# Moving one pair of layer 1 modulation (ada) units from layer 0's MLP steps into layer 1's attention schedule

A Trainium2 kernel in raw Bass, reviewed for correctness before it was run.

## The reference

~~~python
import math
import jax, jax.numpy as jnp
from jax import lax
import numpy as np
D_MODEL = 1024
BATCH = 1
SEQ = 256
DEPTH = 2
HEAD_DIM = 64
N_HEADS_A = 4
N_HEADS_B = 4
N_HEADS_C = 4
N_HEADS_D = 4
WA = N_HEADS_A * HEAD_DIM
WB = N_HEADS_B * HEAD_DIM
WC = N_HEADS_C * HEAD_DIM
WD = N_HEADS_D * HEAD_DIM
MIX_WIDTH = WA + WB + WC + WD
DIFF_HALF = HEAD_DIM // 2
Q_BLOCK = 128
MOBA_BLOCK = 256
MOBA_TOPK = 3
DSA_Q_RANK = 128
DSA_KV_RANK = 128
IDX_HEADS = 4
IDX_DIM = 64
DSA_TOPK_MAX = 256
T5_BUCKETS = 32
T5_MAX_DIST = 128
N_BIAS_HEADS = N_HEADS_A + N_HEADS_B + N_HEADS_D
D_FF = 2816
CONV_WIDTH = 3
EPS = 1e-6
NEG = -1e30
SPLIT_SIZES = (WA, WA, WA,
               WB, WB, WB,
               WC, WC, WC, N_HEADS_C, WC,
               DSA_Q_RANK, DSA_KV_RANK, IDX_DIM, IDX_HEADS)
IN_COLS = sum(SPLIT_SIZES)
kernel_name = "hybrid_parallel_heads_diff_moba_fox_dsa_convffn"
def _rms_norm(x, gain=None):
    xf = x.astype(jnp.float32)
    y = xf * lax.rsqrt(jnp.mean(xf * xf, axis=-1, keepdims=True) + EPS)
    if gain is not None:
        y = y * gain.astype(jnp.float32)
    return y.astype(x.dtype)
def _t5_bucket(dist):
    max_exact = T5_BUCKETS // 2
    d = jnp.maximum(dist, 0)
    ratio = jnp.maximum(d, 1).astype(jnp.float32) / max_exact
    large = max_exact + (jnp.log(ratio) / math.log(T5_MAX_DIST / max_exact)
                         * (T5_BUCKETS - max_exact)).astype(jnp.int32)
    large = jnp.minimum(large, T5_BUCKETS - 1)
    return jnp.where(d < max_exact, d, large)
def _sweep(block_fn, n_blocks):
    out = lax.map(block_fn, jnp.arange(n_blocks))
    nb, b, qb, h, d = out.shape
    return out.transpose(1, 0, 2, 3, 4).reshape(b, nb * qb, h, d)
def _diff_attention(q, k, v, lam, subln_gain, lambda_init, tab):
    S = v.shape[1]
    scale = DIFF_HALF ** -0.5
    kpos = jnp.arange(S)
    def block(i):
        q0 = i * Q_BLOCK
        qb = lax.dynamic_slice_in_dim(q, q0, Q_BLOCK, axis=1)
        dist = (q0 + jnp.arange(Q_BLOCK))[:, None] - kpos[None, :]
        bias = tab[:, _t5_bucket(dist)]
        logits = jnp.einsum('bqhcd,bkhcd->bchqk', qb, k).astype(jnp.float32) * scale + bias
        logits = jnp.where(dist >= 0, logits, NEG)
        p = jax.nn.softmax(logits, axis=-1)
        attn = p[:, 0] - lam * p[:, 1]
        return jnp.einsum('bhqk,bkhd->bqhd', attn.astype(v.dtype), v)
    o = _sweep(block, S // Q_BLOCK)
    return _rms_norm(o, subln_gain) * (1.0 - lambda_init)
def _moba_attention(q, k, v, tab):
    B, S, H, dh = q.shape
    scale = dh ** -0.5
    nb = -(-S // MOBA_BLOCK)
    kk = min(MOBA_TOPK, nb)
    pad = nb * MOBA_BLOCK - S
    kpad = jnp.pad(k, ((0, 0), (0, pad), (0, 0), (0, 0)))
    vpad = jnp.pad(v, ((0, 0), (0, pad), (0, 0), (0, 0)))
    kbh = kpad.reshape(B, nb, MOBA_BLOCK, H, dh).transpose(0, 3, 1, 2, 4)
    vbh = vpad.reshape(B, nb, MOBA_BLOCK, H, dh).transpose(0, 3, 1, 2, 4)
    kmean = jnp.mean(kbh.astype(jnp.float32), axis=3).astype(k.dtype)
    bi = jnp.arange(B)[:, None, None, None]
    hi = jnp.arange(H)[None, None, :, None]
    hi5 = jnp.arange(H)[None, None, :, None, None]
    blk_ids = jnp.arange(nb)
    in_blk = jnp.arange(MOBA_BLOCK)
    def block(i):
        q0 = i * Q_BLOCK
        qb = lax.dynamic_slice_in_dim(q, q0, Q_BLOCK, axis=1)
        qpos = q0 + jnp.arange(Q_BLOCK)
        cur = q0 // MOBA_BLOCK
        gate = jnp.einsum('bqhd,bhnd->bqhn', qb, kmean).astype(jnp.float32)
        gate = jnp.where(blk_ids < cur, gate, NEG)
        _, sel = lax.top_k(gate, kk)
        sel_valid = sel < cur
        ksel = kbh[bi, hi, sel]
        vsel = vbh[bi, hi, sel]
        s_sel = jnp.einsum('bqhd,bqhnkd->bqhnk', qb, ksel).astype(jnp.float32) * scale
        kpos_sel = sel[..., None] * MOBA_BLOCK + in_blk
        dist_sel = qpos[None, :, None, None, None] - kpos_sel
        s_sel = s_sel + tab[hi5, _t5_bucket(dist_sel)]
        s_sel = jnp.where(sel_valid[..., None], s_sel, NEG)
        k_own = lax.dynamic_slice_in_dim(kpad, cur * MOBA_BLOCK, MOBA_BLOCK, axis=1)
        v_own = lax.dynamic_slice_in_dim(vpad, cur * MOBA_BLOCK, MOBA_BLOCK, axis=1)
        dist_own = qpos[:, None] - (cur * MOBA_BLOCK + in_blk)[None, :]
        s_own = jnp.einsum('bqhd,bkhd->bqhk', qb, k_own).astype(jnp.float32) * scale
        s_own = s_own + tab[:, _t5_bucket(dist_own)].transpose(1, 0, 2)[None]
        s_own = jnp.where(dist_own[None, :, None, :] >= 0, s_own, NEG)
        logits = jnp.concatenate([s_sel.reshape(B, Q_BLOCK, H, kk * MOBA_BLOCK), s_own], axis=-1)
        p = jax.nn.softmax(logits, axis=-1).astype(v.dtype)
        p_sel = p[..., :kk * MOBA_BLOCK].reshape(B, Q_BLOCK, H, kk, MOBA_BLOCK)
        p_own = p[..., kk * MOBA_BLOCK:]
        return (jnp.einsum('bqhnk,bqhnkd->bqhd', p_sel, vsel)
                + jnp.einsum('bqhk,bkhd->bqhd', p_own, v_own))
    return _sweep(block, S // Q_BLOCK)
def _forgetting_attention(q, k, v, f_logit):
    S = q.shape[1]
    scale = HEAD_DIM ** -0.5
    cf = jnp.cumsum(jax.nn.log_sigmoid(f_logit.astype(jnp.float32)), axis=1).transpose(0, 2, 1)
    kpos = jnp.arange(S)
    def block(i):
        q0 = i * Q_BLOCK
        qb = lax.dynamic_slice_in_dim(q, q0, Q_BLOCK, axis=1)
        cq = lax.dynamic_slice_in_dim(cf, q0, Q_BLOCK, axis=2)
        dist = (q0 + jnp.arange(Q_BLOCK))[:, None] - kpos[None, :]
        logits = (jnp.einsum('bqhd,bkhd->bhqk', qb, k).astype(jnp.float32) * scale
                  + cq[..., None] - cf[:, :, None, :])
        logits = jnp.where(dist >= 0, logits, NEG)
        p = jax.nn.softmax(logits, axis=-1)
        return jnp.einsum('bhqk,bkhd->bqhd', p.astype(v.dtype), v)
    return _sweep(block, S // Q_BLOCK)
def _dsa_attention(q, k, v, q_idx, k_idx, w_idx, tab):
    B, S, H, dh = q.shape
    scale = dh ** -0.5
    topk = min(DSA_TOPK_MAX, S // 4)
    kpos = jnp.arange(S)
    def block(i):
        q0 = i * Q_BLOCK
        qpos = q0 + jnp.arange(Q_BLOCK)
        qb = lax.dynamic_slice_in_dim(q, q0, Q_BLOCK, axis=1)
        qi = lax.dynamic_slice_in_dim(q_idx, q0, Q_BLOCK, axis=1)
        wi = lax.dynamic_slice_in_dim(w_idx, q0, Q_BLOCK, axis=1)
        score = jnp.einsum('bqhd,bkd->bqhk', qi, k_idx).astype(jnp.float32) * IDX_DIM ** -0.5
        score = jnp.einsum('bqhk,bqh->bqk', jax.nn.relu(score), wi.astype(jnp.float32))
        score = jnp.where((qpos[:, None] >= kpos[None, :])[None], score, NEG)
        _, sel = lax.top_k(score, topk)
        valid = sel <= qpos[None, :, None]
        ksel = jax.vmap(lambda kb, ib: kb[ib])(k, sel)
        vsel = jax.vmap(lambda vb, ib: vb[ib])(v, sel)
        s = jnp.einsum('bqhd,bqkhd->bqhk', qb, ksel).astype(jnp.float32) * scale
        dist = qpos[None, :, None] - sel
        s = s + tab[:, _t5_bucket(dist)].transpose(1, 2, 0, 3)
        s = jnp.where(valid[:, :, None, :], s, NEG)
        p = jax.nn.softmax(s, axis=-1).astype(v.dtype)
        return jnp.einsum('bqhk,bqkhd->bqhd', p, vsel)
    return _sweep(block, S // Q_BLOCK)
def _causal_depthwise_conv(u, w, b):
    C = u.shape[-1]
    out = lax.conv_general_dilated(u, w[:, None, :].astype(u.dtype), window_strides=(1,),
                                   padding=[(CONV_WIDTH - 1, 0)],
                                   dimension_numbers=('NWC', 'WIO', 'NWC'),
                                   feature_group_count=C)
    return out + b
def _conv_glu_ffn(h, w_up, conv_w, conv_b, w_down):
    u = _causal_depthwise_conv(h @ w_up, conv_w, conv_b)
    gate, val = jnp.split(u, 2, axis=-1)
    return (jax.nn.silu(gate) * val) @ w_down
def setup_inputs(seed: int = 0) -> dict:
    key = jax.random.key(seed)
    ks = jax.random.split(key, 20)
    f32 = jnp.float32
    def nrm(k, shape, scale):
        return jax.random.normal(k, shape, f32) * scale
    return {
        "x": nrm(ks[0], (BATCH, SEQ, D_MODEL), 1.0),
        "c": nrm(ks[1], (BATCH, D_MODEL), 1.0),
        "w_ada": nrm(ks[2], (DEPTH, D_MODEL, 6 * D_MODEL), D_MODEL ** -0.5),
        "b_ada": nrm(ks[3], (DEPTH, 6 * D_MODEL), 0.02),
        "norm1_gain": 1.0 + nrm(ks[4], (DEPTH, D_MODEL), 0.02),
        "w_in": nrm(ks[5], (DEPTH, D_MODEL, IN_COLS), D_MODEL ** -0.5),
        "f_bias": 2.0 + nrm(ks[6], (DEPTH, N_HEADS_C), 0.5),
        "diff_lambda": nrm(ks[7], (DEPTH, 4, DIFF_HALF), 0.1),
        "diff_subln_gain": 1.0 + nrm(ks[8], (DEPTH, HEAD_DIM), 0.02),
        "w_dq_up": nrm(ks[9], (DEPTH, DSA_Q_RANK, WD), DSA_Q_RANK ** -0.5),
        "w_didx_q": nrm(ks[10], (DEPTH, DSA_Q_RANK, IDX_HEADS * IDX_DIM), DSA_Q_RANK ** -0.5),
        "w_dkv_up": nrm(ks[11], (DEPTH, DSA_KV_RANK, 2 * WD), DSA_KV_RANK ** -0.5),
        "w_out": nrm(ks[12], (DEPTH, MIX_WIDTH, D_MODEL), MIX_WIDTH ** -0.5),
        "t5_table": nrm(ks[13], (T5_BUCKETS, N_BIAS_HEADS), 0.5),
        "norm2_gain": 1.0 + nrm(ks[14], (DEPTH, D_MODEL), 0.02),
        "w_ffn_up": nrm(ks[15], (DEPTH, D_MODEL, 2 * D_FF), D_MODEL ** -0.5),
        "ffn_conv_w": nrm(ks[16], (DEPTH, CONV_WIDTH, 2 * D_FF), CONV_WIDTH ** -0.5),
        "ffn_conv_b": nrm(ks[17], (DEPTH, 2 * D_FF), 0.02),
        "w_ffn_down": nrm(ks[18], (DEPTH, D_FF, D_MODEL), D_FF ** -0.5),
        "final_gain": 1.0 + nrm(ks[19], (D_MODEL,), 0.02),
    }
def reference(x, c, w_ada, b_ada, norm1_gain, w_in, f_bias, diff_lambda, diff_subln_gain,
              w_dq_up, w_didx_q, w_dkv_up, w_out, t5_table, norm2_gain, w_ffn_up,
              ffn_conv_w, ffn_conv_b, w_ffn_down, final_gain):
    B, S, _ = x.shape
    split_points = np.cumsum(SPLIT_SIZES)[:-1].tolist()
    tab_a = t5_table[:, :N_HEADS_A].T
    tab_b = t5_table[:, N_HEADS_A:N_HEADS_A + N_HEADS_B].T
    tab_d = t5_table[:, N_HEADS_A + N_HEADS_B:].T
    cond = jax.nn.silu(c)
    def heads(t, n):
        return t.reshape(B, S, n, HEAD_DIM)
    for l in range(DEPTH):
        mod = cond @ w_ada[l] + b_ada[l]
        sh1, sc1, g1, sh2, sc2, g2 = [m[:, None, :] for m in jnp.split(mod, 6, axis=-1)]
        h = _rms_norm(x, norm1_gain[l]) * (1.0 + sc1) + sh1
        proj = h @ w_in[l]
        (qa, ka, va, qb, kb, vb, qc, kc, vc, fc, gc,
         qlat, kvlat, kidx, widx) = jnp.split(proj, split_points, axis=-1)
        lambda_init = 0.8 - 0.6 * math.exp(-0.3 * l)
        lq1, lk1, lq2, lk2 = diff_lambda[l]
        lam = jnp.exp(jnp.sum(lq1 * lk1)) - jnp.exp(jnp.sum(lq2 * lk2)) + lambda_init
        o_a = _diff_attention(qa.reshape(B, S, N_HEADS_A, 2, DIFF_HALF),
                              ka.reshape(B, S, N_HEADS_A, 2, DIFF_HALF),
                              heads(va, N_HEADS_A), lam, diff_subln_gain[l], lambda_init, tab_a)
        o_b = _moba_attention(heads(qb, N_HEADS_B), heads(kb, N_HEADS_B), heads(vb, N_HEADS_B), tab_b)
        o_c = _forgetting_attention(heads(qc, N_HEADS_C), heads(kc, N_HEADS_C), heads(vc, N_HEADS_C),
                                    fc + f_bias[l])
        o_c = o_c.reshape(B, S, WC) * jax.nn.sigmoid(gc)
        q_lat = _rms_norm(qlat)
        kv_lat = _rms_norm(kvlat)
        q_d = heads(q_lat @ w_dq_up[l], N_HEADS_D)
        q_i = (q_lat @ w_didx_q[l]).reshape(B, S, IDX_HEADS, IDX_DIM)
        k_d, v_d = jnp.split(kv_lat @ w_dkv_up[l], 2, axis=-1)
        o_d = _dsa_attention(q_d, heads(k_d, N_HEADS_D), heads(v_d, N_HEADS_D), q_i, kidx,
                             widx * IDX_HEADS ** -0.5, tab_d)
        o = jnp.concatenate([o_a.reshape(B, S, WA), o_b.reshape(B, S, WB), o_c,
                             o_d.reshape(B, S, WD)], axis=-1)
        x = x + g1 * (o @ w_out[l])
        h = _rms_norm(x, norm2_gain[l]) * (1.0 + sc2) + sh2
        x = x + g2 * _conv_glu_ffn(h, w_ffn_up[l], ffn_conv_w[l], ffn_conv_b[l], w_ffn_down[l])
    return _rms_norm(x, final_gain)
_drawn_inputs = setup_inputs
def setup_inputs(seed=0):
    import zlib
    import numpy as np
    out = dict(_drawn_inputs(seed))
    spreads = {}
    factors = {'norm1_gain': 4.199,
     'diff_lambda': 3.941,
     'diff_subln_gain': 7.942,
     'norm2_gain': 2.919,
     'ffn_conv_b': 3.515,
     'final_gain': 2.887}
    for name, (base, spread) in spreads.items():
        noise = np.random.default_rng([zlib.crc32(name.encode()), seed]).standard_normal(out[name].shape)
        drawn = base * np.exp(spread * noise) if base else spread * noise
        out[name] = __import__('jax').numpy.asarray(drawn.astype(out[name].dtype))
    for name, factor in factors.items():
        out[name] = (out[name] * factor).astype(out[name].dtype)
    return out
~~~

## The kernel before

This version passed the check below.

Parts that the change does not touch are left out, as marked.

~~~python
import math
from contextlib import ExitStack
import concourse.bass as bass
import numpy as np
from concourse import mybir
F32 = mybir.dt.float32
F32R = mybir.dt.float32r
ACT = mybir.ActivationFunctionType
ALU = mybir.AluOpType
AX = mybir.AxisListType
P = 128
EPS = 1e-6
BIG = 1e30
TAKEN = -3e38
D_MODEL, SEQ, DEPTH, D_FF = 1024, 256, 2, 2816
HEAD, HALF, HEADS = 64, 32, 4
GROUP = HEADS * HEAD
KT = D_MODEL // P
TT = SEQ // P
UC = 256
FT = D_FF // P
STEPS = FT // 2
BUCKETS, T5_MAX = 32, 128
TOPK = min(256, SEQ // 4)
REPEAT = 32
C_FC = 9 * GROUP
IN_COLS = C_FC + HEADS + GROUP + 2 * P + HEAD + HEADS
TAIL = IN_COLS - C_FC
T_GC, T_LAT = HEADS, HEADS + GROUP
T_KIDX = T_LAT + 2 * P
T_WIDX = T_KIDX + HEAD
IN_UNITS = [("tail", 512, TAIL - 512), ("tail", 256, 256), ("tail", 0, 256)]
NARROW = TAIL - 512
IN_UNITS += [(what, g, UC) for g in range(3) for what in "qkv"]
NI = len(IN_UNITS)
NO = D_MODEL // UC
PER_LAYER = NI + NO + 3 * STEPS
RAW = 3
MAPS = [(0, h, c) for h in range(4) for c in range(2)] + [(g, h, 0) for g in (1, 3, 2) for h in range(4)]
TURNS = [0, 1, 3, 2]
OUT_K = [k for g in TURNS for k in (2 * g, 2 * g + 1)]
NM = len(MAPS)
SCALE = [HALF ** -0.5, HEAD ** -0.5, HEAD ** -0.5, HEAD ** -0.5]
V_BADA, V_N1, V_N2, V_CB = 0, 48, 56, 64
V_W0, V_W1 = 128, 128 + 2 * FT
V_W2, V_FIN = 256, 256 + 2 * FT
VROWS = [64 + 2 * FT, 4 * FT, 2 * FT + KT]
def bucket_rows():
    y = np.arange(384)
    dist = SEQ - 1 - y
    exact = BUCKETS // 2
    d = np.maximum(dist, 0)
    ratio = np.maximum(d, 1).astype(np.float32) / np.float32(exact)
    large = exact + (np.log(ratio) / np.float32(math.log(T5_MAX / exact)) * np.float32(BUCKETS - exact)).astype(np.int32)
    bucket = np.where(d < exact, d, np.minimum(large, BUCKETS - 1))
    rows = np.zeros((BUCKETS + 1, 384), np.float32)
    rows[bucket, y] = dist >= 0
    rows[BUCKETS] = dist < 0
    return rows
NA = 6 * D_MODEL // UC
SETUP_ADA = NA // 3
PAIR_TO = NA - 4
PAIR_FROM = [SETUP_ADA, PAIR_TO]
GAP_PAIRS = {1: [(0, PAIR_TO), (0, PAIR_TO + 2)], 2: [(1, PAIR_TO - 4), (1, PAIR_TO - 2)],
             3: [(1, PAIR_TO), (1, PAIR_TO + 2)]}
GAP_BANKS = {1: (5, 6), 2: (3, 2), 3: (5, 6)}
GAP_BANK = {p: b for n in GAP_PAIRS for p, b in zip(GAP_PAIRS[n], GAP_BANKS[n])}
MLP_STEPS = [tuple(range(1, 9)), ()]
LAG = 2
def mlp_ada(l, j):
    if j not in MLP_STEPS[l]:
        return []
    first = 2 * MLP_STEPS[l].index(j)
    return [("ada", l + 1, u) for u in (first, first + 1)]
def gap_units(n):
    return [("ada", l, u + half) for l, u in GAP_PAIRS.get(n, []) for half in range(2)]
def pair_units(l, u):
    return (u // 2, u // 2 + SETUP_ADA // 2) if l == 0 and u < SETUP_ADA else (u, u + 1)
def direct_units():
    units = [("ada", 0, u) for first in range(0, SETUP_ADA, 2) for u in pair_units(0, first)]
    for l in range(DEPTH):
        for e in layer_schedule(l):
            if e[0] == "latents":
                units.append(("dsa", l, 0))
            elif e[0] == "pair":
                units += [("ada", e[1], e[2]), ("ada", e[1], e[2] + 1)]
        units += gap_units(2 * l + 1)
        for j in range(STEPS):
            units += mlp_ada(l, j)
        units += gap_units(2 * l + 2)
    return units
def layer_schedule(l):
    s = []
    pairs = [("pair", l, u) for u in range(PAIR_FROM[l], PAIR_TO, 2)]
    late = list(pairs)
    gap = GAP_PAIRS.get(2 * l, [])
    choose = [("choose", r) for r in range(TOPK // 8)]
    scored, turned = [], []
    at = [0]
    def values(ms):
        for m in ms:
            s.append(("values", m))
            if m % 4 == 3:
                s.append(("heads", m // 4))
            if m == 7:
                s.append(("subln", 0))
            if m == 9:
                s.append(("subln_end", 0))
    def maps(n):
        nonlocal scored, turned
        s.extend(("probs", m) for m in scored)
        values(turned)
        turned = scored
        scored = list(range(at[0], min(at[0] + n, NM)))
        at[0] += len(scored)
        if scored:
            s.append(("scores", scored[0]))
        for m in scored:
            s.append(("softmax", m))
    def split(i):
        s.extend([("split_hi", i), ("split_lo", i)])
    def choice():
        s.append(choose.pop(0))
    def pair():
        if late:
            s.append(late[0])
    def pair_turn():
        if late:
            s.append(("pair_turn",) + late.pop(0)[1:])
    if l == 0:
        s += [("unit", 0, 6, KT), ("evac", 0), ("split_hi", 3), ("unit", 1, 6, KT), ("evac", 1), ("unit", 2, 6, KT),
              ("evac", 2), ("narrow", 0), ("split_lo", 3), ("latents_norm", 0), ("split_hi", 4), ("split_lo", 4),
              ("forget", 0), ("unit", 3, 0, KT), ("evac", 3), ("latents", 0), ("split_hi", 5), ("split_lo", 5)]
    else:
        for k in range(KT):
            s += [("unit", 0, k, k + 1), ("unit", 1, k, k + 1)]
        s += [("evac", 0), ("evac", 1), ("narrow", 0)]
        s += [("split_hi", 3), ("latents_norm", 0), ("split_lo", 3), ("unit", 2, 0, 4)]
        s += [("pair_turn",) + p for p in gap[0:1]]
        s += [("unit", 2, 4, KT), ("evac", 2), ("latents", 0)]
        s += [("pair_turn",) + p for p in gap[1:2]]
        s += [("split_hi", 4), ("split_lo", 4)]
        s += [("split_hi", 5), ("split_lo", 5), ("forget", 0)]
        s += [("unit", 3, 0, KT), ("evac", 3), ("latents_up", 0)]
    def first_half(i):
        s.append(("unit", i, 0, KT // 2))
    def second_half(i):
        s.extend([("unit", i, KT // 2, KT), ("evac", i)])
    if l:
        split(6)
    first_half(4)
    if l == 0:
        s.append(("latents_up", 0))
        split(6)
    second_half(4)
    s += [("index", 0), ("index", 1), ("forget_up", 0), ("index", 2), ("index", 3)]
    split(7)
    first_half(5)
    maps(2)
    second_half(5)
    s.append(("split_hi", 8))
    maps(2)
    s.append(("split_lo", 8))
    choice()
    first_half(6)
    pair()
    choice()
    second_half(6)
    pair_turn()
    s.append(("split_hi", 9))
    maps(2)
    s.append(("split_lo", 9))
    choice()
    first_half(7)
    if l == 0:
        pair()
    maps(2)
    choice()
    second_half(7)
    if l == 0:
        pair_turn()
    s.append(("split_hi", 10))
    maps(2)
    s.append(("split_lo", 10))
    choice()
    first_half(8)
    pair()
    choice()
    second_half(8)
    pair_turn()
    s.append(("split_hi", 11))
    maps(2)
    s.append(("split_lo", 11))
    choice()
    choice()
    first_half(9)
    pair()
    second_half(9)
    pair_turn()
    s.append(("split_hi", NI))
    maps(2)
    s.append(("split_lo", NI))
    first_half(10)
    if l == 0:
        pair()
    maps(2)
    second_half(10)
    if l == 0:
        pair_turn()
    s.append(("split_hi", NI + 1))
    maps(2)
    s.append(("split_lo", NI + 1))
    first_half(11)
    maps(2)
    s.append(("turn", 0))
    second_half(11)
    s.append(("split_hi", NI + 2))
    s += [("probs", m) for m in scored]
    s += [("unit", NI, 0, 2), ("turn", 1), ("split_lo", NI + 2)]
    values(turned)
    s += [("unit", NI + 1, 0, 2), ("turn", 2)]
    values(scored)
    pair()
    s += [("unit", NI, 2, 4), ("unit", NI + 1, 2, 4)]
    pair_turn()
    s += [("unit", NI, 4, 6), ("turn", 3), ("unit", NI + 1, 4, 6), ("unit", NI + 2, 0, 3)]
    assert not late and not choose and at[0] == NM
    for i, k0 in ((NI, 6), (NI + 1, 6), (NI + 2, 3), (NI + 3, 0)):
        s.append(("unit", i, k0, KT))
        if i + RAW < NI + NO + 2:
            s.append(("split_hi", i + RAW))
        s.append(("resid", i - NI))
        if i + RAW < NI + NO + 2:
            s.append(("split_lo", i + RAW))
    s.append(("mean", NO - 1))
    return s
def trunk(nc, x, c, w_ada, b_ada, norm1_gain, w_in, f_bias, diff_lambda, diff_subln_gain, w_dq_up,
          w_didx_q, w_dkv_up, w_out, t5_table, norm2_gain, w_ffn_up, ffn_conv_w, ffn_conv_b,
          w_ffn_down, final_gain, buckets, out):
    DIRECT = direct_units()
    DSLOTS = 4
    direct_at = {u: a for a, u in enumerate(DIRECT)}
    schedules = [layer_schedule(l) for l in range(DEPTH)]
    lam_init = [0.8 - 0.6 * math.exp(-0.3 * l) for l in range(DEPTH)]
    with ExitStack() as ctx:
        def sb(name, shape, dt=F32):
            return ctx.enter_context(nc.sbuf_tensor(name, shape, dt))
        def sem(name):
            return ctx.enter_context(nc.semaphore(name))
        bank = [ctx.enter_context(nc.psum_tensor(f"bank{i}", [P, 512], F32)) for i in range(8)]
        raw = [sb(f"raw{i}", [P, KT * UC]) for i in range(RAW)]
        w_hi = [sb(f"w_hi{i}", [P, KT * UC], F32R) for i in range(RAW)]
        w_lo = [sb(f"w_lo{i}", [P, KT * UC], F32R) for i in range(RAW)]
        direct = [sb(f"direct{i}", [P, KT * UC]) for i in range(DSLOTS)]
        xT = sb("xT", [P, KT, SEQ])
        act_hi = sb("act_hi", [P, KT, SEQ], F32R)
        act_lo = sb("act_lo", [P, KT, SEQ], F32R)
        mlp_hi = sb("mlp_hi", [P, 2, SEQ], F32R)
        mlp_lo = sb("mlp_lo", [P, 2, SEQ], F32R)
        qkT = sb("qkT", [P, 4, 2, 2, SEQ])
        qiT = sb("qiT", [P, 2, SEQ])
        kiT = sb("kiT", [P, SEQ])
        v_sb = sb("v_sb", [P, 4, TT, GROUP])
        tail = sb("tail", [P, TT, TAIL])
        bias = sb("bias", [P, 3 * HEADS, SEQ])
        own_bias = sb("own_bias", [P, HEADS, 3, P])
        chosen_bias = sb("chosen_bias", [P, HEADS, 3, P])
        work = sb("work", [P, 6 * 384])
        heads_out = sb("heads_out", [P, 4, TT, GROUP])
        vec = sb("vec", [P, DEPTH, 384])
        mod = sb("mod", [P, DEPTH, 48])
        amp = sb("amp", [P, 2, KT])
        cond = sb("cond", [P, KT, 32])
        ada_row = sb("ada_row", [P, 512])
        ident = sb("ident", [P, P])
        mean_w = sb("mean_w", [P, 1])
        ones = sb("ones", [P, P])
        minus_half = sb("minus_half", [P, TT])
        root = sb("root", [P, TT])
        upto = sb("upto", [P, SEQ])
        one = sb("one", [P, 1])
        lam_in = sb("lam_in", [P, DEPTH, 4, HALF])
        lam_pr = sb("lam_pr", [P, DEPTH * 2, HALF])
        lam_ex = sb("lam_ex", [P, DEPTH * 2])
        nlam = sb("nlam", [P, DEPTH])
        gain64 = sb("gain64", [P, DEPTH, HEAD])
        fb = sb("fb", [P, DEPTH, HEADS])
        tab = sb("tab", [BUCKETS + 1, 3 * HEADS])
        lat_ss = sb("lat_ss", [P, 4])
        fz = sb("fz", [P, 4, TT * HEADS])
        ncq = sb("ncq", [P, TT * HEADS])
        low = sb("low", [P, 3, 2])
        rsum = sb("rsum", [P, 2, TT, 4])
        rinv = sb("rinv", [P, TT, 4])
        top8 = sb("top8", [P, 8])
        c_rows = sb("c_rows", [KT, P])
        pair = sb("pair", [P, TT, 4, HEAD])
        half = sb("half", [P, 8])
        nrm = sb("nrm", [P, TT * HEADS])
        score = sb("score", [P, 3, P])
        toeplitz = nc.dram_tensor("toeplitz", (3 * HEADS, REPEAT, 384), F32, kind="Internal").ap()
# ... lines 302 to 432 left out
        def pair_bank(l, u):
            if l == 0 and u < SETUP_ADA:
                return bank[(6, 5)[u // 2 % 2]]
            return bank[GAP_BANK.get((l, u), 7)]
# ... lines 437 to 455 left out
        pair_no, sum_no = {}, {}
        for u in range(0, SETUP_ADA, 2):
            pair_no[(0, u)] = len(pair_no)
        for l in range(DEPTH):
            for e in schedules[l]:
                if e[0] == "pair":
                    pair_no[e[1:]] = len(pair_no)
            for p in GAP_PAIRS.get(2 * l + 1, []):
# ... lines 464 to 475 left out
        SC = HEADS + NM
# ... lines 477 to 482 left out
        NT = len(turn_order)
# ... lines 484 to 504 left out
        def _(sp):
# ... lines 506 to 587 left out
            for l in range(DEPTH):
                uses = 0
                for e in schedules[l]:
                    if e[0] == "latents":
                        load_direct(direct_at[("dsa", l, 0)])
                    elif e[0] == "pair":
                        load_direct(direct_at[("ada", e[1], e[2])])
                        load_direct(direct_at[("ada", e[1], e[2] + 1)])
# ... lines 596 to 711 left out
        def _(pe):
# ... lines 713 to 729 left out
            def ada(l, u):
                free = max(u - 2, 0) if l == 0 and u < SETUP_ADA else ada_no(l, u)
                for half in range(2):
                    ada_half(l, u, half, free)
# ... lines 734 to 738 left out
            def ada_columns(l, u, n):
# ... lines 740 to 745 left out
                turned[0] = ada_no(l, u + n)
            turned = [SETUP_ADA]
            def mean_part(n, tiles):
                for k in tiles:
# ... lines 750 to 890 left out
            for l in range(DEPTH):
# ... lines 892 to 894 left out
                for e in schedules[l]:
# ... lines 896 to 909 left out
                    elif st == "mean":
                        mean_square(norm + 1)
                    elif st == "pair":
                        ada(e[1], e[2])
                    elif st == "pair_turn":
# ... lines 915 to 1037 left out
                up_first()
                pairs = GAP_PAIRS[norm + 1]
                ada_turn(*pairs[0])
                for j in range(1, STEPS):
                    up(j, 0)
                    if j == 1:
                        ada_turn(*pairs[1])
                        turned[0] = ada_no(*pairs[1]) + 2
                    up(j, 1)
                    down_product(j - 1)
# ... lines 1048 to 1060 left out
        def _(act):
# ... lines 1062 to 1118 left out
            for l in range(DEPTH):
# ... lines 1120 to 1123 left out
                for e in schedules[l]:
# ... lines 1125 to 1127 left out
                    elif st == "narrow":
                        act.wait_ge(narrow_turned, l + 1)
                        nc.scalar.activation(tail[:, :, TAIL - NARROW:TAIL], bank[6][:, 0:TT * NARROW].rearrange(
                            "p (t n) -> p t n", t=TT), ACT.Copy).then_inc(narrow_read, 1)
                    elif st == "pair" or (st == "pair_turn" and tuple(e[1:]) in GAP_BANK):
                        take_rows(e[1], e[2])
                    elif st == "evac":
# ... lines 1135 to 1262 left out
        def _(dve):
# ... lines 1264 to 1351 left out
            for l in range(DEPTH):
# ... lines 1353 to 1357 left out
                for e in schedules[l]:
# ... lines 1359 to 1443 left out
                    elif st == "heads":
# ... lines 1445 to 1448 left out
                        g = MAPS[4 * i][0]
                        dst = pair[:, :, :, :] if i < 2 else heads_out[:, g, :, :].rearrange("p t (s d) -> p t s d", s=4)
                        ins = nc.vector.tensor_tensor(dst, o, r, ALU.mult)
                        ins.then_inc(o_read, 1)
                        if i < 2:
                            dve.wait_ge(o_read, 5 * l + i + 1)
                            for t in range(TT):
                                last = nc.vector.scalar_tensor_tensor(
                                    heads_out[:, 0, t, i * P:(i + 1) * P].rearrange("p (h d) -> p h d", h=2),
                                    pair[:, t, 1::2, :], nlam[:, l:l + 1], pair[:, t, 0::2, :], ALU.mult, ALU.add)
                                own(last)
                        elif g == 2:
# ... lines 1461 to 1466 left out
                    elif st == "subln":
                        a_heads = heads_out[:, 0, :, :].rearrange("p t (h d) -> p (t h) d", h=HEADS)
                        sq = pair[:, :, :, :].rearrange("p t s d -> p (t s) d")
                        own(nc.vector.tensor_tensor(sq, a_heads, a_heads, ALU.mult))
                        own(nc.vector.tensor_reduce(nrm[:, :], sq, AX.X, ALU.add))
# ... lines 1472 to 1487 left out
                    elif st == "resid":
                        if i == 0:
                            wait_mod(NA * l + PAIR_TO)
                            amplitudes(l, 1)
                        if i == NO - 1:
# ... lines 1493 to 1534 left out
                for e in mlp_ada(l, STEPS - 1 - LAG)[:1]:
                    take_columns(e[1], e[2], 2)
                wait_mod(NA * (l + 1) + (SETUP_ADA if l + 1 < DEPTH else 0))
                if l + 1 < DEPTH:
                    split_lo(unit_no(l + 1, 0), unit_width(0))
# ... lines 1540 to 1557 left out
def kernel(**inputs):
# ... lines 1559 to 1566 left out
    args = [nc.dram_tensor(n, a.shape, mybir.dt.from_np(a.dtype), kind="ExternalInput").ap() for n, a in arrays.items()]
    args.append(nc.dram_tensor("out_0", (1, SEQ, D_MODEL), F32, kind="ExternalOutput").ap())
# ... lines 1569 to 1572 left out
~~~

## The change

The adaptive-modulation product is computed in units of 256 columns, which are spread over the setup, the attention schedules, the gaps at the norms and the MLP steps. This change shortens the MLP share of layer 0 from eight steps to seven. The freed pair, units 14 and 15 of layer 1, becomes a `pair`/`pair_turn` event inside layer 1's own attention schedule. A per-layer upper bound, `PAIR_UPTO`, is added so that the units the gap already handles are not scheduled twice.

~~~diff
--- before.py
+++ after.py
@@ -59,14 +59,15 @@
     return rows
 NA = 6 * D_MODEL // UC
 SETUP_ADA = NA // 3
 PAIR_TO = NA - 4
-PAIR_FROM = [SETUP_ADA, PAIR_TO]
+PAIR_FROM = [SETUP_ADA, PAIR_TO - 6]
+PAIR_UPTO = [PAIR_TO, PAIR_TO - 4]
 GAP_PAIRS = {1: [(0, PAIR_TO), (0, PAIR_TO + 2)], 2: [(1, PAIR_TO - 4), (1, PAIR_TO - 2)],
              3: [(1, PAIR_TO), (1, PAIR_TO + 2)]}
 GAP_BANKS = {1: (5, 6), 2: (3, 2), 3: (5, 6)}
 GAP_BANK = {p: b for n in GAP_PAIRS for p, b in zip(GAP_PAIRS[n], GAP_BANKS[n])}
-MLP_STEPS = [tuple(range(1, 9)), ()]
+MLP_STEPS = [tuple(range(1, 8)), ()]
 LAG = 2
 def mlp_ada(l, j):
     if j not in MLP_STEPS[l]:
         return []
@@ -90,9 +91,9 @@
         units += gap_units(2 * l + 2)
     return units
 def layer_schedule(l):
     s = []
-    pairs = [("pair", l, u) for u in range(PAIR_FROM[l], PAIR_TO, 2)]
+    pairs = [("pair", l, u) for u in range(PAIR_FROM[l], PAIR_UPTO[l], 2)]
     late = list(pairs)
     gap = GAP_PAIRS.get(2 * l, [])
     choose = [("choose", r) for r in range(TOPK // 8)]
     scored, turned = [], []
~~~

## The check

The check is the build for the chip, then a run in the instruction-level simulator with its race detector on. The run must end, and the outputs must be finite and agree with the reference within bounds. The ways it can end:

A. it passes
B. a data race: two accesses to the same memory (SBUF, PSUM or DRAM) that nothing orders, a PSUM bank conflict among them
C. a semaphore race: a wait that different increments can meet, or an increment or clear that is not ordered with a wait and can change what the wait sees
D. deadlock or hang: instructions wait on each other for ever, whether the build finds the cycle, the simulator stops, or the run times out
E. NaN or inf turns up in an output or on the way
F. wrong values: finite, but they differ from the reference by more than the check allows
G. a read of memory that was never written or still holds another tile's data, or an access out of bounds
H. the build refuses the kernel: no space, an operand or instruction that the hardware rules do not allow, or a check of the builder such as low-precision accumulation
I. the chip stops the program with an error

## The review, before the run

**Coverage.** `NA` = 24, `SETUP_ADA` = 8 and `PAIR_TO` = 20.
- Layer 0 is unchanged: setup 0–7, six pairs 8–18, gap 1 with 20 and 22.
- Layer 1 used to get 0–15 from `range(1, 9)`, 16–19 from gap 2 and 20–23 from gap 3.
- It now gets 0–13 from seven steps, 16–19 from gap 2, 14–15 from `range(14, 16, 2)` and 20–23 from gap 3. Each unit appears exactly once.

**Schedule.** For `l == 1`, `late` holds one pair. `pair()` after `first_half(6)` emits it and `pair_turn()` after `second_half(6)` pops it. Later calls do nothing, so `assert not late` holds.

**MLP tail.** `mlp_ada(l, STEPS - 1 - LAG)` asks for step 8, which is no longer in the tuple. It returns `[]`, so the tail loop does nothing. Step 7 falls inside the loop.

**Direct slots.** `DIRECT` and the SP loop both follow the schedule. Near the change the order is 16, 17, 18, 19, dsa, 14, 15, 20. With four slots, 14 reuses the slot of 17 and 15 that of 18. Both earlier units are consumed in the gap, so this looks safe.

**Final values.** `wait_mod(NA * l + PAIR_TO)` at `resid` waits for 44 in layer 1. Units 0–19 are 20 units in any order, and the moved turn precedes `resid`. `sh2` (units 12–15) is therefore complete before use. The wait of 32 after layer 0's MLP is also met by 38 units.

**Bank 7.** `pair_bank(1, 14)` falls through to bank 7, as layer 0's pairs do at the same schedule positions. If `ada_no` is `NA*l + u`, `ada(1, 14)` waits for 38. That is exactly the count after the last MLP unit, so this wait is sufficient.

**Completion order, the least trusted place.** Before the change, all units after setup completed in index order. The index therefore doubled as the number of units already taken. Visible code uses it that way: `free = ... else ada_no(l, u)`, `turned[0] = ada_no(l, u + n)` and `turned[0] = ada_no(*pairs[1]) + 2`.

Now 16–19 are turned early in layer 1, before 14 and 15 have started. The true count when (1,16) begins is 24 + 14 = 38, while `ada_no(1, 16)` would be 40. After (1,18) is turned the true count is 42, while `ada_no(1, 18) + 2` is 44.

Any wait for a gap 2 pair that uses the index as a count therefore asks for two more than exist:
- the guard on the single `ada_row` buffer in `take_rows`;
- the wait for turned columns in `take_mod`;
- the guard before PE reuses banks 3 and 2.

The missing two increments come from (1,14) and (1,15). Their `pair` event comes later in the same in-order streams, so such a wait could never be met.

If `ada_no` instead follows `DIRECT` order, the last MLP call sets `turned[0] = ada_no(1, 14)`. That is 42 where only 38 units are done, which risks the same stall.

**What could save it.** `pair_no` is numbered by walking the schedules, so it adapts if gap 2 is numbered before layer 1's pairs. If every gap 2 wait goes through `pair_no`, or is implied by another semaphore, the kernel passes. The definition of `ada_no` and the bodies of `take_rows` and `take_mod` are not shown, so this is not closed.

**Smaller risks.** Under index numbering, an `ada_row` guard for (1,14) would be too weak: 38 when 42 are done. The pair product follows the turn of (1,18) in PE order, which should cover it. Shapes and dtypes do not change.

Chances: A 38%, B 4%, C 3%, D 48%, E 1%, F 3%, G 1%, H 2%, I 0%.

Forecast: D.

## The result

The version deadlocked.

~~~text
DeadlockException: Deadlock detected!
simulate(): machine quiescent with 18 timeline(s) still parked — deadlock:
  core 0 I-262: parked on SemWait { wait: SyncWait { sync_type: semaphore, id: 132, ant_name: Some("direct_used"), wait_mode: sem_ge_imm, wait_value: Some(26), wait_reg: None }, receive_overhead_ns: 0 }
  core 0 I-3900: parked on SemWait { wait: SyncWait { sync_type: semaphore, id: 137, ant_name: Some("mod_ready"), wait_mode: sem_ge_imm, wait_value: Some(40), wait_reg: None }, receive_overhead_ns: 12 }
  core 0 I-560: parked on SemWait { wait: SyncWait { sync_type: semaphore, id: 146, ant_name: Some("ms_inv"), wait_mode: sem_ge_imm, wait_value: Some(3), wait_reg: None }, receive_overhead_ns: 35 }
  core 0 I-562: parked on DeviceAcquire { device: Engine { engine: Pool, component: WAIT_STAGE }, role: OTHER, parts: DeviceParts { mask: 65535, mode: 0 } }
  core 0 I-564: parked on DeviceAcquire { device: Engine { engine: Pool, component: WAIT_STAGE }, role: OTHER, parts: DeviceParts { mask: 65535, mode: 0 } }
  core 0 I-568: parked on DeviceAcquire { device: Engine { engine: Pool, component: WAIT_STAGE }, role: OTHER, parts: DeviceParts { mask: 65535, mode: 0 } }
  core 0 I-7636: parked on SemWait { wait: SyncWait { sync_type: semaphore, id: 149, ant_name: Some("scaled"), wait_mode: sem_ge_imm, wait_value: Some(17), wait_reg: None }, receive_overhead_ns: 8 }
  core 0 I-7638: parked on DeviceAcquire { device: Engine { engine: Activation, component: WAIT_STAGE }, role: OTHER, parts: DeviceParts { mask: 65535, mode: 0 } }
  core 0 I-7640: parked on DeviceAcquire { device: Engine { engine: Activation, component: WAIT_STAGE }, role: OTHER, parts: DeviceParts { mask: 65535, mode: 0 } }
  core 0 I-7642: parked on DeviceAcquire { device: Engine { engine: Activation, component: WAIT_STAGE }, role: OTHER, parts: DeviceParts { mask: 65535, mode: 0 } }
  core 0 I-7644: parked on DeviceAcquire { device: Engine { engine: Activation, component: WAIT_STAGE }, role: OTHER, parts: DeviceParts { mask: 65535, mode: 0 } }
  core 0 I-7646: parked on DeviceAcquire { device: Engine { engine: Activation, component: WAIT_STAGE }, role: OTHER, parts: DeviceParts { mask: 65535, mode: 0 } }
  core 0 I-7648: parked on DeviceAcquire { device: Engine { engine: Activation, component: WAIT_STAGE }, role: OTHER, parts: DeviceParts { mask: 65535, mode: 0 } }
  core 0 I-7650: parked on DeviceAcquire { device: Engine { engine: Activation, component: WAIT_STAGE }, role: OTHER, parts: DeviceParts { mask: 65535, mode: 0 } }
[cut]
~~~

## The repair

A later version passed the same check. Against the failing version:

~~~diff
--- before.py
+++ after.py
@@ -54,21 +54,20 @@
     large = exact + (np.log(ratio) / np.float32(math.log(T5_MAX / exact)) * np.float32(BUCKETS - exact)).astype(np.int32)
     bucket = np.where(d < exact, d, np.minimum(large, BUCKETS - 1))
     rows = np.zeros((BUCKETS + 1, 384), np.float32)
     rows[bucket, y] = dist >= 0
     rows[BUCKETS] = dist < 0
     return rows
 NA = 6 * D_MODEL // UC
 SETUP_ADA = NA // 3
 PAIR_TO = NA - 4
-PAIR_FROM = [SETUP_ADA, PAIR_TO - 6]
-PAIR_UPTO = [PAIR_TO, PAIR_TO - 4]
-GAP_PAIRS = {1: [(0, PAIR_TO), (0, PAIR_TO + 2)], 2: [(1, PAIR_TO - 4), (1, PAIR_TO - 2)],
+PAIR_FROM = [SETUP_ADA, PAIR_TO - 2]
+GAP_PAIRS = {1: [(0, PAIR_TO), (0, PAIR_TO + 2)], 2: [(1, PAIR_TO - 6), (1, PAIR_TO - 4)],
              3: [(1, PAIR_TO), (1, PAIR_TO + 2)]}
 GAP_BANKS = {1: (5, 6), 2: (3, 2), 3: (5, 6)}
 GAP_BANK = {p: b for n in GAP_PAIRS for p, b in zip(GAP_PAIRS[n], GAP_BANKS[n])}
 MLP_STEPS = [tuple(range(1, 8)), ()]
 LAG = 2
 def mlp_ada(l, j):
     if j not in MLP_STEPS[l]:
         return []
     first = 2 * MLP_STEPS[l].index(j)
@@ -86,19 +85,19 @@
             elif e[0] == "pair":
                 units += [("ada", e[1], e[2]), ("ada", e[1], e[2] + 1)]
         units += gap_units(2 * l + 1)
         for j in range(STEPS):
             units += mlp_ada(l, j)
         units += gap_units(2 * l + 2)
     return units
 def layer_schedule(l):
     s = []
-    pairs = [("pair", l, u) for u in range(PAIR_FROM[l], PAIR_UPTO[l], 2)]
+    pairs = [("pair", l, u) for u in range(PAIR_FROM[l], PAIR_TO, 2)]
     late = list(pairs)
     gap = GAP_PAIRS.get(2 * l, [])
     choose = [("choose", r) for r in range(TOPK // 8)]
     scored, turned = [], []
     at = [0]
     def values(ms):
         for m in ms:
             s.append(("values", m))
             if m % 4 == 3:
~~~

## Which parts matter

Each of these was run through the same check:

- only the part of the repair at lines 95 to 95 (from `pairs = [("pair", l, u) for u in range(PAIR_FROM[l], PAIR_UPTO[l], 2)]`) of the failing version: deadlocked, as before

## Why

**Fault.** The change splits layer 1's modulation units so that they no longer run in index order, while the semaphore that counts them is still compared with an index.

- With `MLP_STEPS = [tuple(range(1, 8)), ()]`, layer 0's MLP does units 0 to 13 of layer 1, one pair fewer than before.
- The pair 14, 15 moves into layer 1's schedule through `PAIR_FROM = [SETUP_ADA, PAIR_TO - 6]` and `PAIR_UPTO = [PAIR_TO, PAIR_TO - 4]`.
- `GAP_PAIRS` entry 2 is left at `(1, PAIR_TO - 4)` and `(1, PAIR_TO - 2)`, units 16 to 19, which come between the two.

**Arithmetic.** The tensor engine's `ada` uses `ada_no(l, u)` as `free` for each `pair` event, and the product of the first gap pair waits for its own `ada_no(l, u)` in the same way. `wait_mod(NA * l + PAIR_TO)` shows that the count of finished units is compared with `NA * l + u`. For the first gap pair that gives 24 + 16 = 40, the value in the parked wait on `mod_ready`. When that gap is reached, 24 units of layer 0 and 14 of layer 1 are done, which makes 38. Before the change it was 24 + 16 = 40, and the wait was met.

**Order.** The waiter is the gap product of (1, 16), whose turn stands at the `unit 2` events of layer 1's schedule. The two missing increments used to come from units 14 and 15; every other unfinished unit also stands at or behind this wait. Their `pair` event is emitted after `first_half(6)`, later in the same in-order stream. The engine thus waits for work that it would issue itself further on.

The other parked waits fit a stop at the third norm. The Pool waits for `ms_inv` 3. The scalar engine waits for `scaled` 17, which is one past two norms of 8 tiles if there is one increment per tile.

**Repair.** Gap 2 becomes `(1, PAIR_TO - 6), (1, PAIR_TO - 4)`, units 14 to 17, and `PAIR_FROM[1]` becomes `PAIR_TO - 2`, so the late pair is 18, 19. The order is again MLP 0–13, gap 14–17, late 18–19, gap 20–23. The first gap unit now asks for 24 + 14 = 38, which is the true count.

The wait itself is unchanged and is now satisfied, so this is a cure. `MLP_STEPS` stays at seven steps, so moving a pair out of the MLP was not wrong in itself.

Dropping `PAIR_UPTO` in `pairs` only goes along with the new start; with the old bound the late range would be empty. Run alone, that line deadlocked as before. It leaves gap 2 starting at 16 after only 38 units, and it also schedules 16 to 19 a second time.

**Not settled.**
- The bodies of `ada_no` and `ada_half` are left out. That I-3900 is the tensor engine's wait is inferred from the value 40 and from its number lying between the Pool's and the scalar engine's. That it guards the product of (1, 16), and not its turn, is inferred from `free` and from `ms_inv` not having reached 3.
- How `direct_used` reaches 26 cannot be counted from the lines printed.
- The message is cut.
- Whether the `GAP_PAIRS` line and the `PAIR_FROM` line are each needed was not run.

## On a chip

It would hang a chip too, since a semaphore wait for 40 that can only reach 38 is never met. The Trainium skill's page "Debugging Trainium Hangs" lists unsatisfiable semaphore waits as a cause of kernel-level hangs; this kernel was not run on a chip.

## The review in hindsight

The forecast was right, and so was the cause. The deciding step was "The true count when (1,16) begins is 24 + 14 = 38, while `ada_no(1, 16)` would be 40." It rests on reading `ada_no` as an index that had doubled as a count. It was followed by the check that units 14 and 15 come later in the same in-order streams. The parked wait on `mod_ready` for 40 is that very number.

The review listed several waits that could stall without choosing one. The visible line `free = max(u - 2, 0) if l == 0 and u < SETUP_ADA else ada_no(l, u)` already pointed at the product's own guard.

The bank 7 paragraph does not conflict with this. Gap 2 uses banks 3 and 2, so once the 38 earlier units are done no modulation unit should still hold bank 7 when (1, 14) begins. The "too weak" under the smaller risks concerns another buffer, `ada_row`. The run stopped before either wait could be tested.

## What to carry to other kernels

When work items are moved between phases, list the new completion order and compare it with every wait that uses an item's index as a count of finished items. Covering each item exactly once is not enough: here the set was complete and the order was not. For each wait, write down the number it asks for and the number of increments that can happen without anything behind it in its own stream. If the missing ones depend on instructions later in the waiter's own in-order stream, it hangs.
